# A change to a kernel

A Trainium2 kernel in Tile. Each change is traced through the code before it is run; then its result is given, and at the end why.

## The inputs

From the reference program:

~~~python
D_MODEL = 1024
BATCH = 1
SEQ = 512
DEPTH = 1
DN_HEADS = 8
DN_HEAD_DIM = 64
DN_WIDTH = DN_HEADS * DN_HEAD_DIM
DN_CONV = 3
DN_CHUNK = 64
ATT_GROUPS = ((128, 1), (512, 4), (2048, 16))
N_GROUPS = 3
ATT_HEADS_PER_GROUP = 8
ATT_HEAD_DIM = 64
ATT_HEADS = N_GROUPS * ATT_HEADS_PER_GROUP
ATT_WIDTH = ATT_HEADS * ATT_HEAD_DIM
ATT_OUT_WIDTH = ATT_HEADS_PER_GROUP * ATT_HEAD_DIM
ATT_BLOCK = 64
ALIBI_MAX = 8.0
D_FF = 2816
FFN_CONV = 3
IN_PROJ_SIZES = (3 * DN_WIDTH, DN_WIDTH, 2 * DN_HEADS, 2 * DN_HEADS,
                 ATT_WIDTH, ATT_WIDTH, ATT_WIDTH, D_MODEL, D_MODEL)
D_IN_PROJ = 3 * DN_WIDTH + DN_WIDTH + 4 * DN_HEADS + 3 * ATT_WIDTH + 2 * D_MODEL
EPS = 1e-6
NEG_INF = -1e30
kernel_name = "hybrid_deltanet_dilated_attn_convffn_block"
_drawn_inputs = setup_inputs
def setup_inputs(seed: int = 0) -> dict:
    key = jax.random.key(seed)
    ks = jax.random.split(key, 17)
    f32 = jnp.float32
    normal = lambda k, shape, scale: jax.random.normal(k, shape, f32) * scale
    dt = jnp.exp(jax.random.uniform(ks[5], (DEPTH, 2, DN_HEADS), f32, np.log(1e-3), np.log(1e-1)))
    return {
        "x": normal(ks[0], (BATCH, SEQ, D_MODEL), 1.0),
        "norm1_w": 1.0 + normal(ks[1], (DEPTH, D_MODEL), 0.05),
        "w_in": normal(ks[2], (DEPTH, D_MODEL, D_IN_PROJ), D_MODEL ** -0.5),
        "dn_conv_w": normal(ks[3], (DEPTH, DN_CONV, 3 * DN_WIDTH), DN_CONV ** -0.5),
        "dn_a_log": jnp.log(jax.random.uniform(ks[4], (DEPTH, 2, DN_HEADS), f32, 1.0, 16.0)),
        "dn_dt_bias": dt + jnp.log(-jnp.expm1(-dt)),
        "dn_out_norm_w": 1.0 + normal(ks[6], (DEPTH, DN_HEAD_DIM), 0.05),
        "attn_q_norm_w": 1.0 + normal(ks[7], (DEPTH, ATT_HEAD_DIM), 0.05),
        "attn_k_norm_w": 1.0 + normal(ks[8], (DEPTH, ATT_HEAD_DIM), 0.05),
        "w_dn_out": normal(ks[9], (DEPTH, DN_WIDTH, D_MODEL), DN_WIDTH ** -0.5),
        "w_attn_out": normal(ks[10], (DEPTH, ATT_OUT_WIDTH, D_MODEL), ATT_OUT_WIDTH ** -0.5),
        "w_o": normal(ks[11], (DEPTH, D_MODEL, D_MODEL), D_MODEL ** -0.5),
        "norm2_w": 1.0 + normal(ks[12], (DEPTH, D_MODEL), 0.05),
        "w_ffn_up": normal(ks[13], (DEPTH, D_MODEL, 2 * D_FF), D_MODEL ** -0.5),
        "ffn_conv_w": normal(ks[14], (DEPTH, FFN_CONV, 2 * D_FF), FFN_CONV ** -0.5),
        "w_ffn_down": normal(ks[15], (DEPTH, D_FF, D_MODEL), D_FF ** -0.5),
    }
def setup_inputs(seed=0):
    import zlib
    import numpy as np
    out = dict(_drawn_inputs(seed))
    spreads = {}
    factors = {'dn_out_norm_w': 2.862, 'attn_q_norm_w': 8.0, 'attn_k_norm_w': 8.0}
    for name, (base, spread) in spreads.items():
        noise = np.random.default_rng([zlib.crc32(name.encode()), seed]).standard_normal(out[name].shape)
        drawn = base * np.exp(spread * noise) if base else spread * noise
        out[name] = __import__('jax').numpy.asarray(drawn.astype(out[name].dtype))
    for name, factor in factors.items():
        out[name] = (out[name] * factor).astype(out[name].dtype)
    return out
~~~

## The kernel

This version passes the check below. Parts that the changes do not touch are left out, as marked.

~~~python
from contextlib import ExitStack
import numpy as np
import concourse.bass as bass
import concourse.bacc as bacc
import concourse.tile as tile
from concourse import mybir
from concourse.bass_utils import run_bass_kernel_spmd
F32 = mybir.dt.float32
F32R = mybir.dt.float32r
I32 = mybir.dt.int32
AF = mybir.ActivationFunctionType
ALU = mybir.AluOpType
AX = mybir.AxisListType
PSUM = bass.MemoryType.PSUM
DRAM = bass.MemoryType.DRAM
D = 1024
T = 512
KD = 8
EPS = 1e-6
NF = 22
BIG = -1e34
SLOPES = [float(np.float32(2.0) ** np.float32(-8.0 * (i + 1) / 24)) for i in range(24)]
V_N1, V_N2, V_CW, V_FCW = 0, 8, 16, 52
V_WQ, V_WK, V_ONW, V_DT, V_AL, V_END = 184, 185, 186, 187, 203, 219
C_ID, C_BO, C_CUM, C_QKM, C_END = 0, 128, 256, 512, 640
C_G0, C_G1, C_G2, C_AEND = 0, 768, 896, 1024
UNITS = [(0, p) for p in range(4)] + [(g, p) for p in range(4) for g in (1, 2)]
GATES = [(n, d) for n in ("GA", "GB") for d in range(8)]
LAST = 5
SEQ = ([("K", 0), ("Q", 0), ("Q", 1), ("Q", 2), ("U", 0), ("Q", 3)] + [("V", i) for i in range(4)]
       + [("Z", 0), ("U", 1), ("Z", 1), ("Z", 2), ("U", 2), ("Z", 3), GATES[0], ("U", 3)]
       + [("GP", 1), ("U", 4), ("U", 5)] + [x for i in range(6, 11) for x in (GATES[i - 3], ("U", i))] + [("U", 11)]
       + GATES[8:]
       + [(n, d) for n in ("YA", "YB") for d in range(8)] + [("WO", d) for d in range(8)])
LOAD, HOP, TRIP, LATE, SOON, EARLY = 4.5, 3.0, 8.0, 1.7, 0.9, 0.6
PACE = 1.0
TAIL, WARM = 2, 11
NBLK = {"K": 8, "Q": 2, "V": 2, "U": 8, "Z": 2, "YB": 1, "GB": 2, "GP": 4, "YA": 1, "GA": 2, "WO": 2}
WIDTH = {"U": 384, ("U", 0): 416}
class Stream:
    def __init__(self, drv, nc, pool, src, widths, ahead, bufs, tag, on_pool=()):
        self.drv, self.nc, self.pool, self.src, self.widths, self.ahead = drv, nc, pool, src, widths, ahead
        self.on_pool = on_pool
        self.bufs, self.tag = bufs, tag
        self.parts, self.loaded = [], []
        self.at = 0
    def load(self, upto):
        while len(self.loaded) < min(upto, len(self.widths)):
            b = len(self.loaded)
            w, wmax = self.widths[b], self.src.shape[2]
            st = self.pool.tile([128, wmax], F32, name="wst", tag="st" + self.tag, bufs=3)
            self.nc.sync.dma_start(st[:, :w], self.src[b, :, :w])
            self.loaded.append(st)
    def fetch(self, upto):
        nc = self.nc
        while len(self.parts) < min(upto, len(self.widths)):
# ... lines 57 to 61 left out
            hi = self.pool.tile([128, wmax], F32R, name="whi", tag="hi" + self.tag, bufs=self.bufs)
            lo = self.pool.tile([128, wmax], F32R, name="wlo", tag="lo" + self.tag, bufs=self.bufs)
# ... lines 64 to 67 left out
    def block(self, ahead=None):
        self.fetch(self.at + 1 + (self.ahead if ahead is None else ahead))
        r = self.parts[self.at]
        self.parts[self.at] = None
        self.at += 1
        return r
class Tiles:
    def __init__(self, stream, per):
        self.s, self.per, self.i, self.cur = stream, per, 0, None
    def next(self):
        if self.i % self.per == 0:
            self.cur = self.s.block()
        j = (self.i % self.per) * 128
        self.i += 1
        return self.cur[0][:, j:j + 128], self.cur[1][:, j:j + 128]
class Slots:
    def __init__(self, n):
        self.t = [0.0] * n
    def ready(self, k, now):
        return len(self.t) >= k and sorted(self.t)[k - 1] <= now
    def take(self, k):
        self.t = sorted(self.t)[k:]
class Driver:
    def __init__(self, nc):
        self.nc = nc
        self.now, self.chains = 0.0, []
        self.ready = self.end = 0.0
        self.free = {"V": 0.0, "S": 0.0, "G": 0.0}
    def reset(self):
        self.now = self.ready = self.end = 0.0
        self.free = {"V": 0.0, "S": 0.0, "G": 0.0}
    def charge(self, e, us):
        t = max(self.free[e], self.ready) + us
        self.free[e] = t
        self.end = max(self.end, t)
    def V(self, n, k=1):
        self.charge("V", k * max(0.28, 0.08 + n * 1.2e-3))
        return self.nc.vector
    def S(self, n, k=1):
        self.charge("S", k * (0.2 + n * 0.83e-3))
        return self.nc.scalar
    def G(self, n):
        self.charge("G", 0.15 + n * 2.2e-3)
        return self.nc.gpsimd
    def pe(self, us):
        self.now += us
        self.ready = max(self.ready, self.now) + 0.2
        self.end = max(self.end, self.ready)
    def add(self, gen, delay=0.0):
        c = [gen, self.now + delay, True, None]
        self.chains.append(c)
        return c
    def step(self, c):
        self.ready = self.end = max(self.now, c[1])
        r = next(c[0], False)
        if r is False:
            c[2] = False
            self.chains.remove(c)
        else:
            end = max(self.end, self.now)
            late = LATE if r == "pe" else SOON if r == "soon" else None
            c[1], c[3] = (end + (r or 0.0), None) if late is None else (end + late, end + EARLY)
        self.ready = self.end = self.now
    def due(self, ahead=0.3):
        batch = False
        while True:
            d = [c for c in self.chains if c[1] <= self.now + ahead or batch and c[3] and c[3] <= self.now]
            if not d:
                return
            c = min(d, key=lambda c: c[1])
            batch = batch or c[3] is not None
            self.step(c)
    def dense(self, cost):
        self.now += cost
        self.ready = self.end = self.now
        self.due()
    def next(self):
        d = min(self.chains, key=lambda c: c[1])
        self.now = max(self.now, d[1])
        self.step(d)
    def until(self, done):
        while not done():
            self.next()
    def finish(self, c):
        self.until(lambda: not c[2])
    def room(self, slots, k=1, spare=0):
        while not slots.ready(k + spare, self.now + 0.3):
            yield 0.3
        slots.take(k)
    def need(self, slots, k=1):
        while not slots.ready(k, self.now + 0.3):
            if len(slots.t) >= k:
                self.now = max(self.now, min(sorted(slots.t)[k - 1], min([c[1] for c in self.chains], default=1e9)))
                self.due(0.0)
            else:
                self.next()
        slots.take(k)
    def give(self, slots, k=1):
        slots.t += [self.end] * k
def hybrid(tc, A, out):
    nc = tc.nc
    ctx = ExitStack()
    def pool(stack, name, side=None, **kw):
        kw.setdefault("reuse_waits", "tile")
        if side:
            kw["side"] = side
        return stack.enter_context(tc.tile_pool(name=name, bufs=1, **kw))
    ctx.enter_context(tc.manual_schedule())
    drv = Driver(nc)
    V, S, G, pe = drv.V, drv.S, drv.G, drv.pe
    cp = pool(ctx, "cp")
    tp = pool(ctx, "tp")
    pd = ctx.enter_context(tc.tile_pool(name="pd", bufs=4, space=PSUM))
    pg = ctx.enter_context(tc.tile_pool(name="pg", bufs=4, space=PSUM))
    dr = ctx.enter_context(tc.tile_pool(name="dr", bufs=1, space=DRAM))
    wp = pool(ctx, "wp")
    n1ctx = ExitStack()
    def dense_ps():
        return pd.tile([128, 512], F32, name="dps", tag="d")
    def small_ps():
        return pg.tile([128, 512], F32, name="gps", tag="g")
    T2, PG, PD = Slots(6), Slots(4), Slots(4)
    def t2(name):
        return tp.tile([128, T], F32, name=name, tag="t2", bufs=6)
    def split(hi, lo, x):
        S(512).activation(hi, x, AF.Copy)
        V(512).tensor_tensor(lo, x, hi.bitcast(F32), ALU.subtract)
    def newton(y, x, tmp, scale, bias):
        n = x.shape[-1]
        V(n).tensor_scalar(x, x, scale, bias, op0=ALU.mult, op1=ALU.add)
        V(n).tensor_scalar(y.bitcast(I32), x.bitcast(I32), -0.5, float(0x5f3759df), op0=ALU.mult, op1=ALU.add)
        for _ in range(3):
            V(n).tensor_mul(tmp, x, y)
            V(n).scalar_tensor_tensor(tmp, tmp, -0.5, y, op0=ALU.mult, op1=ALU.mult)
            V(n).scalar_tensor_tensor(y, tmp, 1.5, y, op0=ALU.add, op1=ALU.mult)
    vec = cp.tile([128, V_END], F32, name="vec")
    con = cp.tile([128, C_END], F32, name="con")
    ident = con[:, C_ID:C_ID + 128]
    nc.sync.dma_start(vec, A["vec"])
    ones = cp.tile([128, 128], F32, name="ones")
    nc.gpsimd.memset(ones, 1.0)
    ws = Stream(drv, nc, wp, A["wa"], [WIDTH.get(x, WIDTH.get(x[0], 512)) for x in SEQ for _ in range(NBLK[x[0]])], 3, 5, "a",
                {b for b, n in enumerate(n for n, _ in SEQ for _ in range(NBLK[n])) if n in ("U", "Q", "V", "Z", "GA", "GB", "GP")})
    wt = Tiles(ws, 4)
    hh, hl = [None] * KD, [None] * KD
    flags = {}
    def parts(k, n):
        hh[k] = cp.tile([128, T], F32R, name="h" + n, tag=f"hh{k}")
        hl[k] = cp.tile([128, T], F32R, name="l" + n, tag=f"hl{k}")
    def hidden(k, xk):
        parts(k, "h")
        w = vec[:, V_N1 + k:V_N1 + k + 1]
        nc.scalar.activation(hh[k], xk, AF.Copy, scale=w)
        nc.vector.scalar_tensor_tensor(hl[k], xk, w, hh[k].bitcast(F32), op0=ALU.mult, op1=ALU.subtract)
    used = []
    def by_classes():
        xr = []
        for k in range(KD):
            while len(xr) < min(k + 2, KD):
                yield from drv.room(T2)
                xr.append(t2("xk"))
                nc.sync.dma_start(xr[-1], A["xt"][:, len(xr) - 1, :])
            while k not in used:
                yield 0.3
            drv.add(by_class(k, xr[k]), -2.0)
    def by_class(k, xk):
        w = vec[:, V_N1 + k:V_N1 + k + 1]
        V(512).scalar_tensor_tensor(xk, xk, w, rstd_[0], op0=ALU.mult, op1=ALU.mult)
        yield -2.0
        parts(k, "r")
        xo = xk.rearrange("p (j r) -> p r j", r=4)
        ho, lo = (a.rearrange("p (r j) -> p r j", r=4) for a in (hh[k], hl[k]))
        S(1024).activation(ho, xo, AF.Copy)
        yield -2.0
        V(900).tensor_tensor(lo, xo, ho.bitcast(F32), ALU.subtract)
        drv.give(T2)
        flags["class", k] = True
        if k == 2:
            flags["rewrite"] = True
        if k == KD - 1:
            del flags["rewrite"]
    acc = cp.tile([128, T], F32, name="acc", tag="rstd")
    def mm3(ps, wh, wl, xh, xl, first, last):
        nc.tensor.matmul(ps, wh, xh, start=first, stop=False)
        nc.tensor.matmul(ps, wh, xl, start=False, stop=False)
        nc.tensor.matmul(ps, wl, xh, start=False, stop=last)
    kps = [dense_ps() for _ in range(4)]
    warm = small_ps()
    for _ in range(WARM):
        nc.tensor.matmul(warm[:, 0:128], ones, ones, start=True, stop=True)
    xs = []
    def load_x(upto):
        while len(xs) < min(upto, KD):
            xs.append(t2("xk"))
            nc.sync.dma_start(xs[-1], A["xt"][:, len(xs) - 1, :])
    load_x(1)
    ws.load(1)
    load_x(2)
    for k in range(KD):
        xk = xs[k]
        ws.fetch(min(k + 2, 8))
        load_x(k + 3)
# ... lines 270 to 284 left out
    rtok = cp.tile([128, 2, 4], F32, name="rtok")
    rtmp = cp.tile([128, 2, 4], F32, name="rtmp")
    rstd_ = []
    def rownorm():
# ... lines 289 to 302 left out
        rstd_.append(cp.tile([128, T], F32, name="rstd", tag="rstd"))
# ... lines 304 to 306 left out
    wqk = cp.tile([128, 1], F32, name="wqk")
    nc.vector.scalar_tensor_tensor(wqk, vec[:, V_WQ:V_WQ + 1], 0.125, vec[:, V_WK:V_WK + 1],
                                   op0=ALU.mult, op1=ALU.mult)
    onwh = cp.tile([128, 1], F32, name="onwh")
# ... lines 311 to 314 left out
    kq = nb.tile([128, 4, 4, 2, 2, 64], F32, name="kq", tag="a")
    cx = nb.tile([128, 2, 4, 8, 64], F32, name="cx", tag="b")
    kt = nb.tile([128, 4, 512], F32, name="kt", tag="c")
    sm = n1.tile([128, 13, 64], F32, name="sm")
    egd = n1.tile([128, 2, 4, 2, 4], F32, name="egd")
    na = n1.tile([128, 2, 8], F32, name="na")
    def cm_dense(rhs_h, rhs_l, n, ps=None):
        if ps is None:
            drv.need(PD)
            ps = dense_ps()
        for k in range(n):
            wh, wl = wt.next()
            mm3(ps, wh, wl, rhs_h(k), rhs_l(k), k == 0, k == n - 1)
            drv.dense(0.695)
        return ps
    def h_dense(ps=None):
        return cm_dense(lambda k: hh[k], lambda k: hl[k], KD, ps)
    def pair_dense():
        drv.need(PD, 2)
        ps = [dense_ps(), dense_ps()]
        for k0 in (0, 4):
            for i in range(2):
                wh, wl = ws.block()
                for k in range(k0, k0 + 4):
                    drv.until(lambda: ("class", k) in flags)
                    c = slice((k - k0) * 128, (k - k0) * 128 + 128)
                    mm3(ps[i], wh[:, c], wl[:, c], hh[k], hl[k], k == 0, k == KD - 1)
                    drv.dense(0.695)
        return ps
    def conv(src, w0, scale_bc):
        w = [vec[:, w0 + i:w0 + i + 1] for i in range(3)]
        pre = t2("pre")
        V(512).tensor_tensor(pre, src, scale_bc, ALU.mult)
        yield pre
        y = t2("cy")
        S(512).activation(y, pre, AF.Copy, scale=w[1])
        yield y
        V(512).scalar_tensor_tensor(y[:, 1:], pre[:, :-1], w[0], y[:, 1:], op0=ALU.mult, op1=ALU.add)
        V(512).scalar_tensor_tensor(y[:, :-1], pre[:, 1:], w[2], y[:, :-1], op0=ALU.mult, op1=ALU.add)
        yield y
    def begin(gen):
        c = drv.add(gen)
        drv.step(c)
    done = {"Q": 0, "K": 0, "V": 0}
    def qkv_tile(n, m, dst, ps, slots):
        while not rstd_:
            yield 0.3
        yield from drv.room(T2, 1, 2)
        tiles = []
# ... lines 364 to 372 left out
        S(512).activation(th, y, AF.Tanh, scale=0.5)
# ... lines 374 to 380 left out
    DIAG = ((0, 0), (1, 1), (0, 1), (1, 0))
    HALF = [slice(0, 64), slice(64, 128)]
# ... lines 383 to 390 left out
    pre0 = n1.tile([128, 2048], F32, name="pre0", tag="tmp")
    ab = pre0[:, 0:128].rearrange("p (s c) -> p s c", s=4)
    def decays():
        row = lambda i: pre0[:, T + i * 64:T + i * 64 + 64]
# ... lines 395 to 399 left out
        for f in range(2):
            for hf in range(2):
                d = f ^ hf
                P = HALF[hf]
# ... lines 404 to 412 left out
        V(64).tensor_scalar(z, u, 2.0, None, op0=ALU.add)
# ... lines 414 to 419 left out
        V(64).scalar_tensor_tensor(sp, sp, 2.0, z, op0=ALU.add, op1=ALU.mult)
        V(64).scalar_tensor_tensor(sp, x, 0.0, sp, op0=ALU.max, op1=ALU.add)
# ... lines 422 to 450 left out
        pt = small_ps()
# ... lines 452 to 456 left out
        for hf in range(2):
            yield
            nc.sync.dma_start(dgd[:, :, hf].rearrange("f s (h t) -> (f s) h t", h=8), gT[:, hf * 64:hf * 64 + 64])
    def sumsq(ps, dst):
        yield from drv.room(T2)
        sq = t2("sq")
        S(512).activation(sq, ps, AF.Square)
        yield
        V(512).tensor_reduce(dst, h8(sq), axis=AX.X, op=ALU.add)
        drv.give(T2)
    ssk = sm[:, SSK].rearrange("p (a s h) -> p a s h", a=2, s=4)
    rq, rk, xk_ = sm[:, RK, 0:32], sm[:, RK, 32:64], sm[:, SSK, 32:64]
    def transposes(src):
        ps = small_ps()
        for p in range(4):
            nc.tensor.transpose(ps[:, p * 128:p * 128 + 128], src(p).rearrange("p f t -> p (f t)"), ident)
        pe(0.6)
        return ps
# ... lines 475 to 487 left out
    def q_norms():
# ... lines 489 to 493 left out
        ps = small_ps()
# ... lines 495 to 507 left out
        V(64).scalar_tensor_tensor(ph2(BT), ph2(BT), 1.0, bc2(tm), op0=ALU.add, op1=ALU.mult)
        V(64).tensor_scalar(sm[:, AA], sm[:, BT], -0.5, None, op0=ALU.mult)
        V(64).scalar_tensor_tensor(sm[:, NRM, 0:32], xk_, 0.5, rk, op0=ALU.mult, op1=ALU.mult)
        for i, own in ((PRE, 0), (POST, 1)):
            G(64).memset(sm[:, i], 1.0)
            for f in range(2):
                P = HALF[f ^ own]
# ... lines 515 to 519 left out
    qd = rp.tile([128, 2, 4, 8, 64], F32, name="qd", tag="a")
    vt = rp.tile([128, 4, 512], F32, name="vt")
    actx = ExitStack()
    ap_ = pool(actx, "att", "right")
    acon = ap_.tile([128, C_AEND], F32, name="acon")
    dgd = dr.tile([2, 4, 2, T], F32, name="dgd")
    daw = dr.tile([4, 24, 128], F32, name="daw")
    dob = dr.tile([4, 128, T], F32, name="dob")
    dog = dr.tile([4, 128, T], F32, name="dog")
    dst = dr.tile([4, 2, T, 4], F32, name="dst")
    ogs, stats, obs_, spilled = {}, {}, [], []
    def att_dense(g, p, before):
# ... lines 532 to 536 left out
        def mm(i, k):
            wh, wl = parts[k]
            c = slice(i * 128, i * 128 + 128)
            mm3(pss[i][:, :width], hh[k][:, c], hl[k][:, c], wh[:, 0:width], wl[:, 0:width], k == 0, k == KD - 1)
            drv.dense(0.53)
# ... lines 542 to 553 left out
        for i in range(4):
            for k in range(KD - TAIL, KD):
                mm(i, k)
            if i == 0:
                before()
                qk = ap_.tile([128, 4, 256], F32, name="qk", tag="qk", bufs=1)
                v = ap_.tile([128, 5, 128], F32, name="v", tag="v", bufs=2)
# ... lines 561 to 581 left out
    def att_norms(u, qk):
        g, p = UNITS[u]
        if g == 0:
            stats[p] = ap_.tile([128, 3, 4, 2, 2], F32, name="stat", tag="stat", bufs=4)
        yield from drv.room(T2, 2)
        ss = ap_.tile([128, 3, 16], F32, name="ass", tag="ass", bufs=2)
# ... lines 588 to 591 left out
        for i in range(2):
            V(512).tensor_reduce(ss[:, 0, i * 8:i * 8 + 8], sqs[i].rearrange("p i (a c) -> p i a c", c=64),
                                 axis=AX.X, op=ALU.add)
        drv.give(T2, 2)
        yield
# ... lines 597 to 599 left out
        V(1024).tensor_tensor(qk4, qk4, ss[:, 1].rearrange("p (i a) -> p i a", a=4)[:, :, :, None]
                              .to_broadcast([128, 4, 4, 64]), ALU.mult)
        yield "pe"
        while u and not flags.get(("scores", u - 1)):
            yield 0.5
        pad = 64 if g == 0 else 0
        yield from drv.room(PG, 2)
        qT = ap_.tile([128, 2, T], F32R, name="qT", tag="qT", bufs=1)
        kT = ap_.tile([128, 2, T + 128], F32R, name="kT", tag="kT", bufs=1)
        pq, pk = small_ps(), small_ps()
        for i in range(4):
            nc.tensor.transpose(pq[:, i * 128:(i + 1) * 128], qk[:, i, 0:128], ident)
        for i in range(4):
            nc.tensor.transpose(pk[:, i * 128:(i + 1) * 128], qk[:, i, 128:256], ident)
        pe(1.0)
        kh, kl = kT[:, 0, pad:pad + T], kT[:, 1, pad:pad + T]
        if g == 0:
            G(64).memset(kT[:, :, 0:64].bitcast(F32), 0.0)
            G(64).memset(kT[:, :, 576:640].bitcast(F32), 0.0)
        S(512).activation(qT[:, 0], pq, AF.Copy)
        S(512).activation(kh, pk, AF.Copy, scale=wqk)
        yield -0.4
        V(512).tensor_tensor(qT[:, 1], pq, qT[:, 0].bitcast(F32), ALU.subtract)
        V(512).scalar_tensor_tensor(kl, pk, wqk, kh.bitcast(F32), op0=ALU.mult, op1=ALU.subtract)
        drv.give(PG, 2)
        flags["qk", u] = qT, kT
        yield
        flags["split", u] = True
    def att_softmax(u, v):
        g, p = UNITS[u]
        stat = stats[p]
        while not flags.get(("split", u)):
            yield 0.3
        qT, kT = flags["qk", u]
        w = 256 if g == 0 else 128
        nt = 512 // w
        sbs, pts = {}, {}
        def scores(b):
            if b == 0:
                yield "pe"
            yield from drv.room(PG, 2)
            pss = [small_ps().rearrange("p (t c) -> p t c", t=nt) for _ in range(2)]
            for t in range(nt):
                i = (b + t) * 128
                for n, (x, y) in enumerate(((0, 0), (0, 1), (1, 0))):
                    for h in range(2):
                        H = slice(h * 64, h * 64 + 64)
                        nc.tensor.matmul(pss[h][:, t], qT[H, x, i:i + 128], kT[H, y, i:i + w],
                                         start=(n == 0), stop=(n == 2))
            if g == 0:
                rel = acon[:, C_G0 + b * 128:C_G0 + b * 128 + 512].rearrange("p (t c) -> p t c", t=2)
            else:
                c0 = C_G1 if g == 1 else C_G2
                rel = acon[:, None, c0:c0 + 128].to_broadcast([128, 4, 128])
            pe(1.5)
            for h in range(2):
                sb = sbs[b, h] = ap_.tile([128, nt, w], F32, name="sb", tag="sb", bufs=3)
                V(512).scalar_tensor_tensor(sb, rel, SLOPES[g * 8 + 2 * p + h], pss[h], op0=ALU.mult, op1=ALU.add)
                drv.give(PG)
                V(512).tensor_reduce(stat[:, g, b:b + nt, h, 0], sb, axis=AX.X, op=ALU.max, negate=True)
                if h == 0:
                    drv.add(exps(b, 0), drv.end - drv.now)
            if b or nt == 4:
                flags["scores", u] = True
            yield
            yield from exps(b, 1)
        def exps(b, h):
            for t in range(nt):
                st = stat[:, g, b + t, h]
                S(w, 1.15).activation(sbs[b, h][:, t], sbs[b, h][:, t], AF.Exp, bias=st[:, 0:1], accum_out=st[:, 1:2])
            yield
            flags["exp", u, b, h] = True
        def turns(b):
            while ("exp", u, b, 0) not in flags or ("exp", u, b, 1) not in flags:
                yield 0.3
            yield "pe"
            yield from drv.room(PG, 2)
            for h in range(2):
                pv = small_ps()
                pt = pts[b, h] = ap_.tile([128, nt, w], F32, name="pt", tag="pt", bufs=2)
                sbf, ptf = sbs[b, h].rearrange("p t c -> p (t c)"), pt.rearrange("p t c -> p (t c)")
                for c in range(0, 512, 128):
                    nc.tensor.transpose(pv[:, c:c + 128], sbf[:, c:c + 128], ident)
                pe(0.5)
                if h:
                    S(512).activation(ptf, pv, AF.Copy)
                else:
                    V(512).tensor_copy(ptf, pv)
                drv.give(PG)
        def values(b):
            yield from drv.room(PG)
            po = small_ps()
            for t in range(nt):
                for c in range(w // 128):
                    for h in range(2):
                        H = slice(h * 64, h * 64 + 64)
                        nc.tensor.matmul(po[H, t * 128:t * 128 + 128], v[:, b + t + c, H],
                                         pts[b, h][:, t, c * 128:c * 128 + 128], start=(c == 0), stop=(c == w // 128 - 1))
            pe(0.8)
            if g == 0:
                S(256).activation(o[:, b * 128:b * 128 + 256], po[:, 0:256], AF.Copy)
            else:
                S(512).activation(o.rearrange("p (j r) -> p r j", r=4), po.rearrange("p (r j) -> p r j", r=4), AF.Copy)
            drv.give(PG)
        yield from scores(0)
        while g == 1 and p and combs[p - 1][2]:
            yield 0.5
        o = ogs[g, p] = ap_.tile([128, T], F32, name="og", tag="og", bufs=3)
        yield from turns(0)
        if g == 0:
            due = drv.end + LATE
            yield from scores(2)
            yield max(0.0, due - drv.now)
            yield from values(0)
            yield
            yield from turns(2)
        yield "pe"
        yield from values(0 if g else 2)
        flags["done", u] = True
        yield
        if g == 0:
            nc.sync.dma_start(dog[p], o)
    def combine(p):
        stat = stats[p]
        yield
        nstat = ap_.tile([128, 3, 4, 2, 2], F32, name="nstat")
        for g in (1, 2):
            nc.sync.dma_start(dst[p, g - 1].rearrange("(i r) c -> i (r c)", r=4),
                              stat[:, g].rearrange("p r h c -> p (r h c)"))
        yield HOP
        for g in (1, 2):
            nc.sync.dma_start(nstat[:, g].rearrange("p a h c -> p a (h c)"),
                              dst[p, g - 1].rearrange("(a p) c -> p a c", p=128))
        V(16).tensor_copy(nstat[:, 0], stat[:, 0])
        yield HOP
        al = ap_.tile([128, 3, 4, 2], F32, name="al")
        nM = ap_.tile([128, 4, 2], F32, name="nM")
        tt = ap_.tile([128, 4, 2], F32, name="tt")
        V(16).tensor_tensor(nM, nstat[:, 0, :, :, 0], nstat[:, 1, :, :, 0], ALU.min)
        V(16).tensor_tensor(nM, nM, nstat[:, 2, :, :, 0], ALU.min)
        for g in range(3):
            V(16).tensor_tensor(al[:, g], nM, nstat[:, g, :, :, 0], ALU.subtract)
        yield
        S(24).activation(al, al, AF.Exp)
        yield
        for g in range(3):
# ... lines 746 to 749 left out
        aw = ap_.tile([128, 3, 2, 4], F32, name="aw")
        V(16).tensor_tensor(aw, al.rearrange("p g a h -> p g h a"),
                                tt.rearrange("p a h -> p h a")[:, None].to_broadcast([128, 3, 2, 4]), ALU.mult)
        yield "pe"
        yield from drv.room(PG)
        yield from drv.room(T2)
        ps = small_ps()
        nc.tensor.transpose(ps[0:24, 0:128], aw.rearrange("p g h a -> p (g h a)"), ident)
        pe(0.3)
# ... lines 759 to 763 left out
        o = ogs[0, p] = ap_.tile([128, T], F32, name="og", tag="og", bufs=3)
# ... lines 765 to 790 left out
    vT = nv.tile([128, 4, 4, 2, 64], F32, name="vT")
    def v_tokens():
        for s in range(4):
            yield from drv.room(PG)
            ps = transposes(lambda p: vT[:, p, s])
            V(512).tensor_tensor(h8(vt[:, s]), h8(ps), bc64(sm[:, NRM, s * 8:s * 8 + 8]), ALU.mult)
            drv.give(PG)
            yield 0.5
        vctx.close()
    def gram(s):
        yield from drv.room(PG, 2)
        pg_ = [small_ps(), small_ps()]
        for p in range(4):
            for e, hf in DIAG:
                R = HALF[e]
# ... lines 806 to 819 left out
    def masks(f, s):
        G(512).tensor_tensor(cx[:, f, s], cx[:, f, s], bc64(hs(AA, f, s)), ALU.mult)
        c = C_QKM + f * 64
        G(512).tensor_tensor(qd[:, f, s], qd[:, f, s], con[:, None, c:c + 64].to_broadcast([128, 8, 64]), ALU.mult)
        yield
    dgs = {}
    def gram_pre(s):
        for f in range(2):
            dg = dgs[s, f] = nv.tile([128, T], F32, name="dg", tag="dg", bufs=2)
            for hf in range(2):
                nc.sync.dma_start(dg[HALF[hf]], dgd[f, s, hf][None].to_broadcast([64, T]))
        yield LOAD
        for f in range(2):
            dg = dgs[s, f]
            V(512).tensor_tensor(h8(dg), h8(dg), bc64(hs(GS, f, s)), ALU.subtract)
            V(512).scalar_tensor_tensor(dg, dg, -1.0, dg, op0=ALU.mult, op1=ALU.min)
            yield
            S(512).activation(dg, dg, AF.Exp)
    def chain():
# ... lines 839 to 857 left out
        dl = dr.tile([128, 2, 32, 32], F32, name="dl")
        dx = dr.tile([2, 128, 2, 32, 32], F32, name="dx")
        lt = n3.tile([128, 2, 32, 32], F32, name="lt", tag="lt")
        xi = n3.tile([128, 2, 32, 32], F32, name="xi", tag="xi")
        tmp = n1.tile([128, 2048], F32, name="tmp", tag="tmp")
# ... lines 863 to 865 left out
        for f in range(2):
            for a in range(2):
                for b in range(2):
                    P = slice(a * 64 + b * 32, a * 64 + b * 32 + 32)
# ... lines 870 to 884 left out
        xt_ = n3.tile([128, 2, 32, 32], F32, name="xt_", tag="lt")
# ... lines 886 to 890 left out
        aux = n1.tile([128, 2, 32, 32], F32, name="aux", tag="tmp")
        cxf = cx.rearrange("p f s h t -> p f (s h) t")
        for f in range(2):
            for a in range(2):
                fwd = f == a
                for b in range(2):
                    P = slice(a * 64 + b * 32, a * 64 + b * 32 + 32)
# ... lines 898 to 900 left out
                P = slice(a * 64 + b * 32, a * 64 + b * 32 + 32)
# ... lines 902 to 906 left out
        qt = n3.tile([128, 2, 32, 32], F32, name="qt", tag="xi")
# ... lines 908 to 930 left out
        for f, blk in enumerate(blks):
            for n0 in (0, 16):
# ... lines 933 to 942 left out
                for i, (P0, P1, fwd) in enumerate(blk):
                    PO = P0 if fwd else P1
# ... lines 945 to 954 left out
        oo = n1.tile([128, 4, 512], F32, name="oo", tag="tmp")
# ... lines 956 to 959 left out
        for st in range(8):
            f, s = (0, st) if st < 4 else (1, 7 - st)
            hv = [HALF[f], HALF[1 - f]]
            vs = n5.tile([128, 512], F32, name="vs", tag="vs", bufs=2)
            G(512).tensor_tensor(h8(vs), h8(vt[:, s]), bc64(hs(PRE, f, s)), ALU.mult)
            r = vs
            if st:
# ... lines 967 to 973 left out
                r = n5.tile([128, 512], F32, name="r", tag="r", bufs=1)
# ... lines 975 to 983 left out
            for h in range(8):
                for d in range(2):
                    P = hv[d]
# ... lines 987 to 989 left out
            if st < 7:
                w2 = n5.tile([128, 512], F32, name="w2", tag="w2", bufs=1)
                V(512).tensor_tensor(h8(w2), h8(pw), bc64(hs(PO2, f, s)), ALU.mult)
                w1 = n5.tile([128, 512], F32, name="w1", tag="w1", bufs=1)
# ... lines 994 to 1003 left out
                Sn = n5.tile([128, 2, 4, 64], F32, name="S", tag="S", bufs=2)
# ... lines 1005 to 1014 left out
            else:
                w1 = n5.tile([128, 512], F32, name="w1", tag="w1", bufs=1)
# ... lines 1017 to 1023 left out
            for h in range(8):
                for d in range(2):
                    P = hv[d]
                    nc.tensor.matmul(po[P, h * 64:h * 64 + 64], qd[P, f, s, h], w1[P, h * 64:h * 64 + 64],
                                     start=True, stop=True)
            if st:
# ... lines 1030 to 1035 left out
                t3 = n5.tile([128, 512], F32, name="t3", tag="t3", bufs=1)
# ... lines 1037 to 1058 left out
    def norms():
        for u in range(12):
            while u not in soft:
                yield 0.3
            yield from att_norms(u, soft[u][0])
    def queue():
        for u in range(12):
            while u not in soft:
                yield 0.3
            yield from att_softmax(u, soft[u][1])
            g, p = UNITS[u]
            if g == 2:
                combs[p] = drv.add(combine(p))
    drv.add(norms())
    att = drv.add(queue())
    def att_unit(u):
        def before():
            drv.until(lambda: (u == 0 or ("qk", u - 1) in flags) and (u < 2 or ("done", u - 2) in flags))
        soft[u] = att_dense(*UNITS[u], before)
    dsz = dr.tile([4, 128, T], F32, name="dsz")
    dgt = dr.tile([16, 128, T], F32, name="dgt")
    def out_gate(p, ps):
# ... lines 1081 to 1085 left out
        th = t2("zth")
        S(512).activation(th, z, AF.Tanh, scale=0.5)
        S(512).activation(z, z, AF.Copy, scale=onwh)
        yield
        V(512).scalar_tensor_tensor(z, th, 1.0, z, op0=ALU.add, op1=ALU.mult)
        yield
        S(0).dma_start(dsz[p], z)
        drv.give(T2, 2)
    def gate(i, ps, classes):
        yield from drv.room(T2)
        t = t2("gt")
        if classes:
            S(1024).activation(t.rearrange("p (j r) -> p r j", r=4), ps.rearrange("p (r j) -> p r j", r=4), AF.Tanh,
                               scale=0.5)
            drv.give(PD)
        else:
            V(512).tensor_tensor(t, ps, rstd_[0], ALU.mult)
            drv.give(PD)
            yield
            S(512).activation(t, t, AF.Tanh, scale=0.5)
        S(0).dma_start(dgt[i], t)
        drv.give(T2)
    order = SEQ[1:SEQ.index(("YA", 0))]
    classes = False
    def dense(n, i):
        if n == "U":
            att_unit(i)
        elif n == "Q" and i < 3:
            drv.need(PG)
            begin(qkv_tile("Q", i, kq[:, i, :, 1], h_dense(small_ps()), PG))
            if i == 1:
                nc.sync.dma_start(acon, A["acon"])
        elif n == "Q":
            begin(qkv_tile("Q", i, kq[:, i, :, 1], h_dense(), PD))
        elif n == "V":
            begin(qkv_tile("V", 8 + i, vT[:, i], h_dense(), PD))
        elif n == "GP":
            for j, ps in enumerate(pair_dense()):
                begin(gate(i + j, ps, True))
        elif n == "Z":
            begin(out_gate(i, h_dense()))
# ... lines 1127 to 1136 left out
    ob2 = nb.tile([128, 2, 4, T], F32R, name="ob2", tag="a")
    oa2 = nb.tile([128, 2, 4, T], F32R, name="oa2", tag="b")
    sz = nb.tile([128, 4, 512], F32, name="sz", tag="c")
    ga = rp.tile([128, 8, T], F32, name="ga", tag="a")
# ... lines 1141 to 1144 left out
    def reload():
        for p in spilled:
            yield from drv.room(T2)
            x = t2("xo")
            nc.sync.dma_start(x, dob[p])
            yield LOAD
            split(obh[:, p], obl[:, p], x)
            drv.give(T2)
# ... lines 1153 to 1155 left out
    def post():
        fo = n1.tile([128, 5, 32], F32, name="fo")
# ... lines 1158 to 1203 left out
    mh = mp.tile([128, KD, T], F32R, name="mh")
    ml = mp.tile([128, KD, T], F32R, name="ml")
    gb = []
    def load_gb(upto):
        while len(gb) < min(upto, KD):
            gb.append(t2("gb"))
            nc.sync.dma_start(gb[-1], dgt[KD + len(gb) - 1])
# ... lines 1211 to 1214 left out
        V(512).scalar_tensor_tensor(b, b, 1.0, yb, op0=ALU.add, op1=ALU.mult)
# ... lines 1216 to 1222 left out
    x1 = xp.tile([128, KD, T], F32, name="x1")
    h2h = [cp.tile([128, T], F32R, name="h2h", tag=f"hh{k}") for k in range(KD)]
    h2l = [cp.tile([128, T], F32R, name="h2l", tag=f"hl{k}") for k in range(KD)]
    xs.clear()
    acc2 = xp.tile([128, T], F32, name="acc2")
# ... lines 1228 to 1230 left out
        xk = xs[d]
        ps = cm_dense(lambda k: mh[:, k], lambda k: ml[:, k], KD)
# ... lines 1233 to 1248 left out
    def norm2():
        ps = small_ps()
# ... lines 1251 to 1255 left out
        ps = small_ps()
        for i in range(4):
            nc.tensor.transpose(ps[:, i * 128:i * 128 + 128], rtok[:, 0, i:i + 1].to_broadcast([128, 128]), ident)
        rstd2 = cp.tile([128, T], F32, name="rstd2", tag="rstd")
        nc.vector.tensor_copy(rstd2, ps)
        rs_.append(rstd2)
    def up():
        return cm_dense(lambda k: h2h[k], lambda k: h2l[k], KD)
    def conved(ps, w0, scale_bc):
        y = None
        for t in conv(ps, w0, scale_bc):
            if y is None:
                drv.give(PD)
            y = t
        return y
# ... lines 1271 to 1274 left out
    ah = f2.tile([128, 11, T], F32R, name="ah")
    al_ = f2.tile([128, 11, T], F32R, name="al_")
    t2 = lambda name: f2.tile([128, T], F32, name=name, tag="f2", bufs=6)
# ... lines 1278 to 1292 left out
def prep(inputs):
# ... lines 1294 to 1299 left out
    def cm(w):
        k, m = w.shape[0] // 128, w.shape[1] // 128
        return w.reshape(k, 128, m, 128).transpose(2, 0, 1, 3)
    def rows(t):
        return list(t.reshape(-1, 4, 128, 128).transpose(0, 2, 1, 3).reshape(-1, 128, 512))
    src = {"Q": cm(wqkv[:, :512]), "V": cm(wqkv[:, 1024:]), "Z": cm(wz), "GB": cm(wgb), "GA": cm(wga),
           "YB": cm(f("w_attn_out")[0]), "YA": cm(f("w_dn_out")[0]), "WO": cm(f("w_o")[0])}
    blocks = []
    for n, i in SEQ:
# ... lines 1309 to 1321 left out
        blocks += new
    wa = np.zeros((len(blocks), 128, 512), np.float32)
    for i, b in enumerate(blocks):
        wa[i, :, :b.shape[1]] = b
    up = f("w_ffn_up")[0]
    ug, uu = cm(up[:, :2816]), cm(up[:, 2816:])
    upt = np.stack([ug, uu], 1).reshape(2, 11 * 2 * 8, 128, 128)
    dn = f("w_ffn_down")[0].reshape(2, 11, 128, 8, 128).transpose(0, 3, 1, 2, 4).reshape(2, 88, 128, 128)
    tiles = np.concatenate([upt[0], dn[0], upt[1], dn[1]])
    wb = tiles.reshape(-1, 8, 128, 128).transpose(0, 2, 1, 3).reshape(-1, 128, 1024)
    col = lambda v: v.reshape(-1, 128).T
    pc = lambda w: w.reshape(3, -1, 128).transpose(2, 1, 0).reshape(128, -1)
    two = lambda v: np.concatenate([v, v])[:, None]
    fc = f("ffn_conv_w")[0].reshape(3, 2, NF, 128).transpose(3, 2, 1, 0).reshape(128, -1)
    def phase(v):
        r = np.stack([v, v[::-1]])
        return np.repeat(r.transpose(1, 0, 2).reshape(2, 16), 64, axis=0)
    vec = np.concatenate([col(f("norm1_w")[0]), col(f("norm2_w")[0]), pc(f("dn_conv_w")[0]), fc,
                          two(f("attn_q_norm_w")[0]), two(f("attn_k_norm_w")[0]), two(f("dn_out_norm_w")[0]),
                          phase(f("dn_dt_bias")[0]), phase(f("dn_a_log")[0])], axis=1)
    assert vec.shape[1] == V_END
    i = np.arange(128)[:, None]
    j = np.arange(128)[None, :]
    jj = np.arange(256)[None, :] - 64
    rel = np.abs(i - jj)
    base = np.where(rel <= 64, -rel, BIG)
    g0 = [np.where(jj >= 0, base, BIG), base, np.where(jj < 128, base, BIG)]
    rel = np.abs(i - j)
    g1 = np.where(rel <= 64, -4.0 * rel, BIG)
    g2 = np.where((i - j) % 4 == 0, -4.0 * rel, BIG)
    same = i // 64 == j // 64
    pre, suf = same & (i <= j), same & (i >= j)
    low = j < 64
    cum0 = np.where(low, pre, suf)
    cum1 = np.where(low, suf, pre)
    f64 = np.arange(64)[None, :]
    fm, bm = f64 >= i % 64, f64 <= i % 64
    m0 = np.where(i < 64, fm, bm)
    m1 = np.where(i < 64, bm, fm)
    con = np.concatenate([np.eye(128), same, cum0, cum1, m0, m1], axis=1)
    acon = np.concatenate(g0 + [g1, g2], axis=1)
    assert con.shape[1] == C_END and acon.shape[1] == C_AEND
    xt = x.T.reshape(8, 128, T).transpose(1, 0, 2)
    r = {"xt": xt, "vec": vec, "con": con, "acon": acon, "wa": wa, "wb": wb}
    return {k: np.ascontiguousarray(v.astype(np.float32)) for k, v in r.items()}
def kernel(**inputs):
    arrays = prep(inputs)
    nc = bacc.Bacc("TRN2", target_bir_lowering=False, num_devices=1)
    A = {n: nc.dram_tensor("in_" + n, a.shape, F32, kind="ExternalInput").ap() for n, a in arrays.items()}
    out = nc.dram_tensor("out_0_dram", (128, KD, T), F32, kind="ExternalOutput").ap()
    with tile.TileContext(nc) as tc:
        hybrid(tc, A, out)
    r = run_bass_kernel_spmd(nc, [{"in_" + n: a for n, a in arrays.items()}], core_ids=[0])
    o = r.results[0]["out_0_dram"]
    return np.ascontiguousarray(o.transpose(2, 1, 0)).reshape(1, T, D)
~~~

## The check

Each version is built for the chip and then run in the instruction-level simulator with its race detector on. The run must end, and the outputs must be finite and agree with the reference within bounds. A version can fail by a data race, a semaphore race, a deadlock, NaN or inf, wrong values, a read of memory that it has not written, or a refusal by the build. The simulator fills memory that was never written with NaN and refuses most reads of bytes that still belong to an earlier tile. Tile gives a tile its slot at its first write; tiles of one tag take their slots in the order in which the code first writes them, while other ready work may be reordered; a deadlock over slots is found when the kernel is built.

## Change 1, to the kernel above

~~~diff
--- before.py
+++ after.py
@@ -23,7 +23,7 @@
 V_N1, V_N2, V_CW, V_FCW = 0, 8, 16, 52
 V_WQ, V_WK, V_ONW, V_DT, V_AL, V_END = 184, 185, 186, 187, 203, 219
 C_ID, C_BO, C_CUM, C_QKM, C_END = 0, 128, 256, 512, 640
-C_G0, C_G1, C_G2, C_AEND = 0, 768, 896, 1024
+C_G0, C_G1, C_G2, C_AEND = 0, 768, 896, 928
 UNITS = [(0, p) for p in range(4)] + [(g, p) for p in range(4) for g in (1, 2)]
 GATES = [(n, d) for n in ("GA", "GB") for d in range(8)]
 LAST = 5
@@ -219,6 +219,8 @@
         w = vec[:, V_N1 + k:V_N1 + k + 1]
         nc.scalar.activation(hh[k], xk, AF.Copy, scale=w)
         nc.vector.scalar_tensor_tensor(hl[k], xk, w, hh[k].bitcast(F32), op0=ALU.mult, op1=ALU.subtract)
+    tokens = lambda x: x.rearrange("p (a b r) -> p r b a", b=4, r=4)
+    classes_of = lambda x: x.rearrange("p (r b a) -> p r b a", r=4, b=4)
     used = []
     def by_classes():
         xr = []
@@ -235,8 +237,8 @@
         V(512).scalar_tensor_tensor(xk, xk, w, rstd_[0], op0=ALU.mult, op1=ALU.mult)
         yield -2.0
         parts(k, "r")
-        xo = xk.rearrange("p (j r) -> p r j", r=4)
-        ho, lo = (a.rearrange("p (r j) -> p r j", r=4) for a in (hh[k], hl[k]))
+        xo = tokens(xk)
+        ho, lo = (classes_of(a) for a in (hh[k], hl[k]))
         S(1024).activation(ho, xo, AF.Copy)
         yield -2.0
         V(900).tensor_tensor(lo, xo, ho.bitcast(F32), ALU.subtract)
@@ -616,11 +618,15 @@
         if g == 0:
             G(64).memset(kT[:, :, 0:64].bitcast(F32), 0.0)
             G(64).memset(kT[:, :, 576:640].bitcast(F32), 0.0)
-        S(512).activation(qT[:, 0], pq, AF.Copy)
-        S(512).activation(kh, pk, AF.Copy, scale=wqk)
-        yield -0.4
-        V(512).tensor_tensor(qT[:, 1], pq, qT[:, 0].bitcast(F32), ALU.subtract)
-        V(512).scalar_tensor_tensor(kl, pk, wqk, kh.bitcast(F32), op0=ALU.mult, op1=ALU.subtract)
+        if g == 2:
+            S(512).activation(qT[:, 0].bitcast(F32), pq, AF.Copy)
+            V(512).tensor_scalar(kh.bitcast(F32), pk, wqk, None, op0=ALU.mult)
+        else:
+            S(512).activation(qT[:, 0], pq, AF.Copy)
+            S(512).activation(kh, pk, AF.Copy, scale=wqk)
+            yield -0.4
+            V(512).tensor_tensor(qT[:, 1], pq, qT[:, 0].bitcast(F32), ALU.subtract)
+            V(512).scalar_tensor_tensor(kl, pk, wqk, kh.bitcast(F32), op0=ALU.mult, op1=ALU.subtract)
         drv.give(PG, 2)
         flags["qk", u] = qT, kT
         yield
@@ -649,8 +655,7 @@
             if g == 0:
                 rel = acon[:, C_G0 + b * 128:C_G0 + b * 128 + 512].rearrange("p (t c) -> p t c", t=2)
             else:
-                c0 = C_G1 if g == 1 else C_G2
-                rel = acon[:, None, c0:c0 + 128].to_broadcast([128, 4, 128])
+                rel = acon[:, None, C_G1:C_G1 + 128].to_broadcast([128, 4, 128])
             pe(1.5)
             for h in range(2):
                 sb = sbs[b, h] = ap_.tile([128, nt, w], F32, name="sb", tag="sb", bufs=3)
@@ -699,11 +704,59 @@
             if g == 0:
                 S(256).activation(o[:, b * 128:b * 128 + 256], po[:, 0:256], AF.Copy)
             else:
-                S(512).activation(o.rearrange("p (j r) -> p r j", r=4), po.rearrange("p (r j) -> p r j", r=4), AF.Copy)
+                S(512).activation(tokens(o), classes_of(po), AF.Copy)
             drv.give(PG)
-        yield from scores(0)
+        def blocks():
+            yield "pe"
+            yield from drv.room(PG, 2)
+            ps = [small_ps()[:, 0:128].rearrange("p (t c) -> p t c", t=4) for _ in range(2)]
+            B = [slice(b * 32, b * 32 + 32) for b in range(4)]
+            q, k = (a[:, 0].bitcast(F32) for a in (qT, kT))
+            for t in range(4):
+                for b in range(4):
+                    for h in range(2):
+                        H, c = HALF[h], slice(t * 128 + b * 32, t * 128 + b * 32 + 32)
+                        nc.tensor.matmul(ps[h][B[b], t], q[H, c], k[H, c], start=True, stop=True)
+            pe(1.6)
+            sb = ap_.tile([128, 2, 4, 32], F32, name="sb", tag="sb", bufs=3)
+            sf = sb.rearrange("p h t c -> p (h t) c")
+            pt = []
+            for h in range(2):
+                pt.append(ap_.tile([128, 4, 128], F32, name="pt", tag="pt", bufs=2))
+                G(512).memset(pt[h], 0.0)
+            rel = acon[:, None, C_G2:C_G2 + 32].to_broadcast([128, 4, 32])
+            for h in range(2):
+                V(128).scalar_tensor_tensor(sb[:, h], rel, SLOPES[16 + 2 * p + h], ps[h], op0=ALU.mult, op1=ALU.add)
+            drv.give(PG, 2)
+            flags["scores", u] = True
+            m = stat[:, 2, :, :, 0].rearrange("p t h -> p h t")
+            V(256).tensor_reduce(m, sb, axis=AX.X, op=ALU.max, negate=True)
+            V(256).tensor_tensor(sb, sb, m[:, :, :, None].to_broadcast([128, 2, 4, 32]), ALU.add)
+            yield
+            S(256).activation(sf, sf, AF.Exp)
+            yield
+            V(256).tensor_reduce(stat[:, 2, :, :, 1].rearrange("p t h -> p h t"), sb, axis=AX.X, op=ALU.add)
+            for b in range(4):
+                for h in range(2):
+                    V(128).transpose(pt[h][B[b], :, B[b]], sb[B[b], h])
+            yield "pe"
+            yield from drv.room(PG)
+            po = small_ps()
+            for t in range(4):
+                for h in range(2):
+                    nc.tensor.matmul(po[HALF[h], t * 128:t * 128 + 128], v[:, t, HALF[h]], pt[h][:, t], start=True, stop=True)
+            pe(1.2)
+            S(512).activation(tokens(o), classes_of(po), AF.Copy)
+            drv.give(PG)
+            flags["done", u] = True
+            yield
         while g == 1 and p and combs[p - 1][2]:
             yield 0.5
+        if g == 2:
+            o = ogs[g, p] = ap_.tile([128, T], F32, name="og", tag="og", bufs=3)
+            yield from blocks()
+            return
+        yield from scores(0)
         o = ogs[g, p] = ap_.tile([128, T], F32, name="og", tag="og", bufs=3)
         yield from turns(0)
         if g == 0:
@@ -724,8 +777,9 @@
         yield
         nstat = ap_.tile([128, 3, 4, 2, 2], F32, name="nstat")
         for g in (1, 2):
-            nc.sync.dma_start(dst[p, g - 1].rearrange("(i r) c -> i (r c)", r=4),
-                              stat[:, g].rearrange("p r h c -> p (r h c)"))
+            for b in range(4):
+                nc.sync.dma_start(dst[p, g - 1].rearrange("(a b r) c -> b a (r c)", b=4, r=4)[b],
+                                  stat[b * 32:b * 32 + 32, g].rearrange("p r h c -> p (r h c)"))
         yield HOP
         for g in (1, 2):
             nc.sync.dma_start(nstat[:, g].rearrange("p a h c -> p a (h c)"),
@@ -1095,8 +1149,7 @@
         yield from drv.room(T2)
         t = t2("gt")
         if classes:
-            S(1024).activation(t.rearrange("p (j r) -> p r j", r=4), ps.rearrange("p (r j) -> p r j", r=4), AF.Tanh,
-                               scale=0.5)
+            S(1024).activation(tokens(t), classes_of(ps), AF.Tanh, scale=0.5)
             drv.give(PD)
         else:
             V(512).tensor_tensor(t, ps, rstd_[0], ALU.mult)
@@ -1347,8 +1400,9 @@
     base = np.where(rel <= 64, -rel, BIG)
     g0 = [np.where(jj >= 0, base, BIG), base, np.where(jj < 128, base, BIG)]
     rel = np.abs(i - j)
+    rel = np.abs(4 * (i % 32 - j % 32) + i // 32 - j // 32)
     g1 = np.where(rel <= 64, -4.0 * rel, BIG)
-    g2 = np.where((i - j) % 4 == 0, -4.0 * rel, BIG)
+    g2 = -16.0 * np.abs(i % 32 - np.arange(32)[None, :])
     same = i // 64 == j // 64
     pre, suf = same & (i <= j), same & (i >= j)
     low = j < 64
~~~

### Trace

1. The hunks in order.
- `C_AEND` 1024 to 928: shape of `acon`.
- New views `tokens` (token = 16a+4b+r, viewed r,b,a) and `classes_of` (column = 128r+32b+a).
- `by_class`: `hh[k]`, `hl[k]` written through the new views.
- `att_norms`, g == 2: writes `qT[:, 0]` and `kh` through `.bitcast(F32)`; `qT[:, 1]`, `kl` and `yield -0.4` are skipped.
- `scores`: `rel` for g != 0 always from `C_G1`.
- `values`: output copy through the new views.
- New `blocks()`: two `pg` banks, 32 fp32 score matmuls, tags `sb`, `pt`, `og`, GpSimd memsets, VectorE transposes, 8 value matmuls; the `combs` wait moves above `scores(0)`.
- `combine`: 8 DMAs into `dst` instead of 2.
- `gate`: new views.
- `prep`: new `rel`, `g1`, `g2` of width 32.

2. Constants. `g0` gives 3×256 = 768, `g1` 128, `g2` 32: 928, equal to `C_AEND`. `blocks` reads columns 896..927, inside the tile.

3. Do the layouts agree? Column 128r+32b+a holds token 16a+4b+r, with a in 0..31: 512/16 = 32. In class tile r, row i = 32b+a has class position 4a+b. `4 * (i % 32 - j % 32) + i // 32 - j // 32` is the difference of those positions, so `g1` is the old mask permuted. For g == 2 the old mask kept (i−j)%4 == 0 with bias −4·rel, i.e. same b, rel = 4|Δa|, bias −16|Δa|; the new `g2` equals that. `values`, `gate` and `blocks` all invert with `tokens(...)`, `classes_of(...)`. Each view has three free dims, partitions on dim 0 only. The body of `att_dense` that fills `qk` and `v` is partly left out; the printed `mm` takes `hh[k][:, c]` tile by tile, which carries the permutation through.

4. `combine`. For b = 0: `dst` row 16a+0+r, source partitions 0..31, free (r h c) = 16 floats, matching `(r c)` = 4×4. For b = 3: rows 16a+12..16a+15, partitions 96..127. The four DMAs cover 512 rows once each, with a contiguous last dim. The read-back into `nstat` is unchanged and is ordered by Tile's dependency on `dst`.

5. Who writes `q`, `k` before `blocks` reads them? With pad = 0, `kh` = `kT[:, 0, 0:512]`. The reads run c = 0..31 (t=0, b=0), 288..319 (t=2, b=1), 480..511 (t=3, b=3). All written. `qT[:, 1]`, `kT[:, 1]` and `kT` columns 512..639 are not read, because g == 2 returns before `scores`. The write and the matmul read both use the F32 view; the Trainium skill does not say how a builder treats an F32 view of an F32R tile. The g == 0 memsets write `kT` through the same kind of view.

6. PSUM reads in `att_norms`. ScalarE reads `pq`, VectorE reads `pk`: two live tiles, two banks. `tensor_scalar` has one PSUM tensor input and the SBUF pointer `wqk`. The dropped yield only paces the emission.

7. Score matmuls. Trip t=0, b=0, h=0: `q[0:64, 0:32]`, K=64, M=32, N=32, output `ps[0][0:32, 0]`. h=1: rows 64..127, output `ps[1][0:32, 0]`. Trip b=3: output partitions 96..127. Can two row tiles meet in one bank? The Trainium skill, "PSUM — Partial Sum Buffer", states that different row tiles may not write one bank at once, while column tiles may. `ps[h]` pairs each bank with one row half `HALF[h]`, which closes it. Every matmul has `start=True, stop=True`; the clear touches bits, not data, so columns of earlier t survive. The 16 matmuls per bank cover 128 partitions × 128 columns, exactly what `ps[h]` exposes to the VectorE read.

8. Is output start 96 legal? The Trainium skill, "TensorE: Matmul & The Clock Gate", lists tile positions 0/32/64/96, with the output's start partition fixing the column tile, and reports a measured 4×4 packing. The same page carries a remark that quadrant 3 of the `xbus_sel` table is unsupported, and says that field left the matmul on trn2. A 64-row by 32-column tile at column 96 is new in this kernel; the measured packing supports column 96, so the printed lines break no stated rule.

9. Softmax. `sb` is [128,2,4,32], 1 KiB per partition, below the 2 KiB of the tag. `m` views `stat[:, 2, :, :, 0]` as [p,h,t], matching the reduce over the last axis of `sb`. It holds −max, so the add gives ≤ 0 and Exp lies in (0,1]; the diagonal has bias 0 and the maximum gives 1, so the sum is at least 1. Column 1 of `stat` is written by the second reduce, so all 16 floats per partition that `combine` sends are written. All SBUF inputs start at partition 0.

10. VectorE transposes. `sb[B[b], h]` is [32,4,32], output `pt[h][B[b], :, B[b]]` is [32,4,32], the same quadrant. The Trainium skill, "VectorE: DVE Perf Modes", states that this transpose works on independent 32×32 blocks, so each t yields key on partition, query on column. The off-diagonal blocks are zero from `G(512).memset(pt[h], 0.0)`, which Tile orders before the transposes as a write to the same tile. There is one SBUF input, so no two-quadrant pair arises.

11. Value matmuls. `v[:, t, HALF[h]]` is K=128, M=64; `pt[h][:, t]` is N=128; output `po[HALF[h], t*128:...]`. Both halves use all 128 rows, so one row tile. Eight matmuls fill 128×512. The `v` indices 0..3 are those `values(0)` read for g == 2 (b+t+c with b=c=0).

12. Slots. `pt` has bufs=2; `queue` runs units in turn, so unit u−1 has emitted its `values` matmuls before the memsets of unit u, and those matmuls depend on nothing later on GpSimd. `og`, bufs=3: for p, tiles (1,p), (2,p), (0,p). The g == 1 unit still waits for `combs[p - 1]` before allocating, now earlier. Can that earlier wait lock up? Of the driver's slots, `combine(p-1)` needs PG and T2 only; `att_norms(u)` has given back both before `split`, and `att_norms(u+1)` waits on `scores` before `room(PG, 2)`. PG is balanced: take 2, give 2, take 1, give 1. `before()` of unit u+1 needs `done` of u−1, already set. `flags["scores", u]` follows the matmul emission, so the single `qT` slot is reused after its readers. `flags["done", u]` is set in `blocks`.

13. Weighing. Indices, masks, coverage and slot counts all agree, and single fp32 matmuls should keep the accuracy of the three-term split. No printed line leads to a fault. The remaining risk is a build refusal, of the 64×32 tile at partition 96, the 3-D transpose or the F32 view; after it, a slot deadlock through omitted lines. The riskiest new access is the score matmul into `ps[h][B[b], t]`, closed against bank conflict by `ps = [small_ps()[:, 0:128]... for _ in range(2)]` indexed by h. The version is forecast to pass.

Verdict before the run: it passes the check (chance of passing: 66 in 100).

### Result

The version passed the check. It also gave the right result on a Trainium2 chip.

## Why change 1 passed

A near version failed with a data race:

~~~text
PsumBankConflict: PSUM bank conflict (core 0): PE WRITE(gps_3337) and the earlier PE WRITE(gps_3337) both use PSUM bank 7, partitions 0-31, and nothing orders them: the earlier instruction is PE instruction #1571 and engine PE is only synchronized with PE instructions through #1555. PSUM collision: two Tensor Engine matmuls from different row tiles (stationary operands at SBUF partitions 0 and 64, tiling mode 64x32) write the same PSUM bank quadrant (partitions 0-31 and 0-31) without ordering. The PE array runs different row tiles of one tiling mode concurrently; on trn2 this is NRT error 1004 (PSUM_COLLISION) at 4 or more fp32 columns per matmul and silently wrong sums at 1-2 columns.
[cut]
~~~

From that version to this one:

~~~diff
--- before.py
+++ after.py
@@ -709,6 +709,6 @@
         def blocks():
             yield "pe"
-            yield from drv.room(PG)
-            ps = small_ps()[:, 0:256].rearrange("p (h t c) -> p h t c", h=2, t=4)
+            yield from drv.room(PG, 2)
+            ps = [small_ps()[:, 0:128].rearrange("p (t c) -> p t c", t=4) for _ in range(2)]
             B = [slice(b * 32, b * 32 + 32) for b in range(4)]
             q, k = (a[:, 0].bitcast(F32) for a in (qT, kT))
@@ -717,12 +717,16 @@
                     for h in range(2):
                         H, c = HALF[h], slice(t * 128 + b * 32, t * 128 + b * 32 + 32)
-                        nc.tensor.matmul(ps[B[b], h, t], q[H, c], k[H, c], start=True, stop=True)
+                        nc.tensor.matmul(ps[h][B[b], t], q[H, c], k[H, c], start=True, stop=True)
             pe(1.6)
             sb = ap_.tile([128, 2, 4, 32], F32, name="sb", tag="sb", bufs=3)
             sf = sb.rearrange("p h t c -> p (h t) c")
+            pt = []
+            for h in range(2):
+                pt.append(ap_.tile([128, 4, 128], F32, name="pt", tag="pt", bufs=2))
+                G(512).memset(pt[h], 0.0)
             rel = acon[:, None, C_G2:C_G2 + 32].to_broadcast([128, 4, 32])
             for h in range(2):
-                V(128).scalar_tensor_tensor(sb[:, h], rel, SLOPES[16 + 2 * p + h], ps[:, h], op0=ALU.mult, op1=ALU.add)
-            drv.give(PG)
+                V(128).scalar_tensor_tensor(sb[:, h], rel, SLOPES[16 + 2 * p + h], ps[h], op0=ALU.mult, op1=ALU.add)
+            drv.give(PG, 2)
             flags["scores", u] = True
             m = stat[:, 2, :, :, 0].rearrange("p t h -> p h t")
@@ -733,14 +737,13 @@
             yield
             V(256).tensor_reduce(stat[:, 2, :, :, 1].rearrange("p t h -> p h t"), sb, axis=AX.X, op=ALU.add)
-            pt = ap_.tile([128, 2, 4, 32], F32, name="pt", tag="pt", bufs=2)
-            V(256).transpose(pt.rearrange("p h t c -> p (h t c)"), sb.rearrange("p h t c -> p (h t c)"))
+            for b in range(4):
+                for h in range(2):
+                    V(128).transpose(pt[h][B[b], :, B[b]], sb[B[b], h])
             yield "pe"
             yield from drv.room(PG)
             po = small_ps()
             for t in range(4):
-                for b in range(4):
-                    for h in range(2):
-                        nc.tensor.matmul(po[HALF[h], t * 128 + b * 32:t * 128 + b * 32 + 32], v[B[b], t, HALF[h]],
-                                         pt[B[b], h, t], start=True, stop=True)
+                for h in range(2):
+                    nc.tensor.matmul(po[HALF[h], t * 128:t * 128 + 128], v[:, t, HALF[h]], pt[h][:, t], start=True, stop=True)
             pe(1.2)
             S(512).activation(tokens(o), classes_of(po), AF.Copy)
~~~

The weakest place is the new tiled matmuls in `blocks()`. Each score matmul takes its stationary operand from `q[H, c]`, at SBUF partition 0 for h=0 and 64 for h=1, so neighbouring matmuls belong to two row tiles. The Trainium skill, "PSUM — Partial Sum Buffer", states the rule: different row tiles must not write one bank × quadrant at once, while column tiles may share a bank.

The near version wrote `ps[B[b], h, t]`, with both h in one `small_ps()` tile. For b=0 both writes land in partitions 0-31 of one bank. This matches the message: partitions 0 and 64, tiling mode 64x32, one tile `gps_3337`, bank 7. Message and page agree. Here `ps = [small_ps()[:, 0:128]... for _ in range(2)]`, indexed by h, gives each row tile its own bank, as `pss[h]` does in `scores`.

The near version's value matmuls read `v[B[b], t, HALF[h]]`, four row tiles writing the same partitions of `po`. That is likely a second conflict under the same rule (not run). This version contracts over all 128 rows with `v[:, t, HALF[h]]`. The off-diagonal blocks of `pt[h]` are zeroed by `G(512).memset(pt[h], 0.0)`, so `po` sees one row tile.

The trace in hindsight. Step 7 decided it: one bank per `HALF[h]`, which the near version lacked and whose lack its message reports as a collision. Step 11 closed the same risk for `po`. The result settles the doubts left open in steps 5, 8 and 13: the F32 view of the F32R tiles, the 64×32 tile with output at partition 96, the 3-D VectorE transpose and a slot deadlock. The build accepted the kernel and the chip run was right. Step 3 rested partly on the left-out body of `att_dense`, and step 12 on left-out parts of `combine` and `att_norms`.

To carry over. When a change adds matmuls whose stationary operands start at different SBUF partitions (row tiles), check that the ones of one tiling mode writing the same 32-partition quadrant go to different PSUM banks or are ordered, for the value matmuls as well as the score matmuls. Contracting over all 128 rows against a zero-filled operand removes the row tiling.
